# A change to a kernel

A Trainium2 kernel in Tile. Each change is traced through the code before it is run; then its result is given, and at the end why.

## The inputs

From the reference program:

~~~python
D_MODEL = 1024
BATCH = 1
SEQ = 1024
DEPTH = 2
CHUNK = 64
Q_BLOCK = 128
N_MIXERS = 2
N_A_LAYERS = (DEPTH + 1) // 2
N_B_LAYERS = DEPTH // 2
FOX_HEADS = 16
FOX_HEAD_DIM = D_MODEL // FOX_HEADS
GLA_HEADS = 4
GLA_DK = D_MODEL // 2
GLA_DV = D_MODEL
GLA_HK = GLA_DK // GLA_HEADS
GLA_HV = GLA_DV // GLA_HEADS
GLA_RANK = 16
GLA_TAU = 16.0
FFN_HIDDEN = int(math.ceil(8 * D_MODEL / 3 / 256) * 256)
N_MOD = 6
EPS = 1e-6
kernel_name = "fox_gla_adaln_hybrid_trunk"
_drawn_inputs = setup_inputs
def setup_inputs(seed: int = 0) -> dict:
    key = jax.random.key(seed)
    ks = jax.random.split(key, 20)
    f32 = jnp.float32
    def nrm(k, shape, fan_in, mult=1.0):
        return jax.random.normal(k, shape, f32) * (mult * fan_in ** -0.5)
    D = D_MODEL
    fox_cols = 3 * D + FOX_HEADS
    gla_cols = 2 * GLA_DK + 2 * GLA_DV + GLA_RANK
    return {
        "x": jax.random.normal(ks[0], (BATCH, SEQ, D), f32),
        "c": jax.random.normal(ks[1], (BATCH, D), f32),
        "ada_w": nrm(ks[2], (DEPTH, D, N_MOD * D), D, 0.5),
        "ada_b": 0.01 * jax.random.normal(ks[3], (DEPTH, N_MOD * D), f32),
        "norm1_g": 1.0 + 0.02 * jax.random.normal(ks[4], (DEPTH, D), f32),
        "norm2_g": 1.0 + 0.02 * jax.random.normal(ks[5], (DEPTH, D), f32),
        "ffn_w_in": nrm(ks[6], (DEPTH, D, 2 * FFN_HIDDEN), D),
        "ffn_w_out": nrm(ks[7], (DEPTH, FFN_HIDDEN, D), FFN_HIDDEN),
        "fox_w_in": nrm(ks[8], (N_A_LAYERS, D, fox_cols), D),
        "fox_b_f": jax.random.uniform(ks[9], (N_A_LAYERS, FOX_HEADS), f32, 1.0, 4.0),
        "fox_w_out": nrm(ks[10], (N_A_LAYERS, D, D), D),
        "gla_w_in": nrm(ks[11], (N_B_LAYERS, D, gla_cols), D),
        "gla_w_a2": nrm(ks[12], (N_B_LAYERS, GLA_RANK, GLA_DK), GLA_RANK),
        "gla_b_a": 0.1 * jax.random.normal(ks[13], (N_B_LAYERS, GLA_DK), f32),
        "gla_g_o": 1.0 + 0.02 * jax.random.normal(ks[14], (N_B_LAYERS, GLA_DV), f32),
        "gla_w_out": nrm(ks[15], (N_B_LAYERS, GLA_DV, D), GLA_DV),
        "final_g": 1.0 + 0.02 * jax.random.normal(ks[16], (D,), f32),
    }
def setup_inputs(seed=0):
    import zlib
    import numpy as np
    out = dict(_drawn_inputs(seed))
    spreads = {}
    factors = {'ada_b': 3.433,
     'norm1_g': 6.463,
     'norm2_g': 6.647,
     'gla_b_a': 5.56,
     'gla_g_o': 8.0,
     'final_g': 2.865}
    for name, (base, spread) in spreads.items():
        noise = np.random.default_rng([zlib.crc32(name.encode()), seed]).standard_normal(out[name].shape)
        drawn = base * np.exp(spread * noise) if base else spread * noise
        out[name] = __import__('jax').numpy.asarray(drawn.astype(out[name].dtype))
    for name, factor in factors.items():
        out[name] = (out[name] * factor).astype(out[name].dtype)
    return out
~~~

## The kernel

This version passes the check below. Parts that the changes do not touch are left out, as marked.

~~~python
from collections import deque
from contextlib import ExitStack, contextmanager
import concourse.bass as bass
import concourse.tile as tile
from concourse import mybir
from concourse._compat import with_exitstack
from concourse.masks import make_identity
F32 = mybir.dt.float32
FR = mybir.dt.float32r
BF16 = mybir.dt.bfloat16
I32 = mybir.dt.int32
AF = mybir.ActivationFunctionType
ALU = mybir.AluOpType
P = 128
S = 1024
# ... lines 16 to 22 left out
NB = S // (2 * CH)
EPS = 1e-6
NSLOT = 54
class Ring:
# ... lines 27 to 30 left out
    def __call__(self, shape, dtype, name):
        s = self.q.popleft()
        self.q.append(s)
# ... lines 34 to 39 left out
def trunk(ctx, tc, x, c, ada_w, ada_b, norm1_g, norm2_g, ffn_w_in, ffn_w_out,
# ... lines 41 to 46 left out
    big = ctx.enter_context(tc.tile_pool(name="big", bufs=1))
# ... lines 48 to 50 left out
    def ps_rings(*counts):
        r, i = [], 0
        for n in counts:
            r.append(Ring(psp, [f"b{j}" for j in range(i, i + n)]))
# ... lines 55 to 63 left out
    class Views:
        def __init__(self, slots, n, shape, nm, dtype=F32):
            self.v = []
            for s in slots:
                t = big.tile([P, n] + shape, dtype, tag=s, name=f"{nm}_{s}")
# ... lines 69 to 85 left out
    ENG = {"P": mybir.EngineType.PE, "D": mybir.EngineType.DVE, "A": mybir.EngineType.Activation,
           "G": mybir.EngineType.Pool, "S": mybir.EngineType.SP}
    def in_order(n):
        last = {}
        for i in nc.cur_bb.bb.instructions[n:]:
            for e, t in ENG.items():
# ... lines 92 to 96 left out
    def weave(a, ta, b, tb, lags=None):
# ... lines 98 to 101 left out
        while a_on or b_on:
            n = len(bb)
            if a_on and (not b_on or ca * tb <= cb * ta):
# ... lines 105 to 107 left out
                for e, h in hist.items():
                    new = [i for i in bb[n:] if i.engine == ENG[e]]
                    h.append(new[-1] if new else h[-1] if h else None)
            else:
# ... lines 112 to 114 left out
                for e, h in hist.items():
# ... lines 116 to 143 left out
    def enter_ffn():
        sl = list(ws.q)
        opr_["r"], opr_["sg"] = Ring(big, sl[:6]), sl[6:]
# ... lines 147 to 151 left out
        opr_["x"] = Views(list(wr.q), 2, [HALF], "xv").v
    def enter_out():
        sl = list(ws.q)
        opr_["r"], opr_["sg"] = Ring(big, sl[2:]), sl[:2]
        opr_["n"] = [0, 0]
        opr_["x"] = Views(list(wr.q), 2, [HALF], "xv").v
        opr_["a"] = opr_["x"] + Views(sl[:2], 2, [HALF], "wa").v
# ... lines 159 to 167 left out
    def leave_ffn():
        if opr_:
            ws.q = deque(opr_["sg"] + list(opr_["r"].q))
            opr_.clear()
    def load_w(src, name, ws=ws, later=False):
        srcs = src if isinstance(src, tuple) else (src,)
        kk, m = srcs[0].shape[0] // P, sum(s_.shape[1] for s_ in srcs)
        raw = wr([P, kk, m], F32, name)
        c0 = 0
        for s_ in srcs:
            nc.sync.dma_start(raw[:, :, c0:c0 + s_.shape[1]], s_.rearrange("(k p) m -> p k m", p=P))
            c0 += s_.shape[1]
        leave_ffn()
        w = Pair(ws([P, kk, m], FR, name + "h"), ws([P, kk, m], FR, name + "l"))
# ... lines 182 to 201 left out
    def behind_one(e, at):
# ... lines 203 to 205 left out
        for i in bb[n:]:
            if i.engine == ENG[e]:
                tc.add_manual_dep(i, at.name, mybir.DependencyInfo(
                    mybir.DependencyClass.NoSync, mybir.DependencyReason.DATA), reason="order")
    @contextmanager
    def behind_all():
# ... lines 212 to 214 left out
        for i in bb[n:]:
            for e, at in split_after.items():
                if i.engine == ENG[e]:
                    tc.add_manual_dep(i, at.name, mybir.DependencyInfo(
                        mybir.DependencyClass.NoSync, mybir.DependencyReason.DATA), reason="order")
    def load_w16(src, name, ws=ws, later=False):
        raw = wr([P, 8, 16], F32, name)
        nc.sync.dma_start(raw, src.rearrange("(k p) m -> p k m", p=P))
        w = ws([P, 8, P], FR, name)
# ... lines 224 to 237 left out
    class Weights:
# ... lines 239 to 242 left out
        def next(self):
            while self.loads and len(self.got) < self.depth:
                f, *a = self.loads.popleft()
                self.got.append(f(*a))
            return self.got.popleft()
# ... lines 248 to 252 left out
        cs = hsl(hf)
# ... lines 254 to 273 left out
    take = lambda n: [fr.popleft() for _ in range(n)]
# ... lines 275 to 286 left out
    bank = lambda i, shape, nm: psp.tile(shape, F32, tag=f"b{i}", name=nm)
# ... lines 288 to 391 left out
    def ada_steps(l, j, acc, raw_of, nt, ahead):
        steps, got = deque(range(32 // nt)), deque()
        def load():
            if not steps:
                return
            n = steps.popleft()
            raw = raw_of([P, nt * 256], F32, f"ada{l}{j}{n}").rearrange("p (t c) -> p t c", t=nt)
            ada_load(raw, l, j, n, nt)
            got.append(raw)
        for _ in range(ahead):
            load()
        for n in range(32 // nt):
# ... lines 404 to 406 left out
            raw = got.popleft()
# ... lines 408 to 422 left out
    class Pace:
        def __init__(self):
            self.q = deque()
            self.at = 0.0
        def __call__(self, t):
            self.at += t
            while self.q and self.at >= 0:
                w = next(self.q[0], None)
                if w is None:
                    self.q.popleft()
                else:
                    self.at -= w
            if not self.q:
                self.at = 0.0
# ... lines 437 to 440 left out
    def ada1_queue(js, acc, raws_):
        r = Cycle(raws_)
        for j in js:
            ada1.q.append(ada_steps(1, j, acc, r, 2, len(raws_) - 1))
# ... lines 445 to 451 left out
    def new_h(nm):
        return [Pair(big.tile([P, S], FR, tag=H_SL[2 * k], name=f"{nm}h{k}"),
                     big.tile([P, S], FR, tag=H_SL[2 * k + 1], name=f"{nm}l{k}")) for k in range(8)]
# ... lines 455 to 462 left out
        cs = slice(4 * hf, 4 * hf + 4)
# ... lines 464 to 504 left out
    xT_d = tc.dram_tile([8, P, S], F32, name="xT_d")
# ... lines 506 to 524 left out
    def h_rb():
# ... lines 526 to 528 left out
        rbs.append(rb)
    def rb_copy():
        t = big.tile([P, HALF], F32, tag=rb_sl, name="rbs")
        nc.scalar.copy(t, rbs[0])
        rbs.append(t)
# ... lines 534 to 550 left out
    def first_acc(hf):
        return [(w, bank(3 * hf + i, [P, HALF], f"{nm}s{hf}"))
                for i, (nm, w) in enumerate((("f", wf), ("q", wq0), ("k", wk0)))]
# ... lines 554 to 569 left out
    def rms_cols(ss, nm, psr, n=4):
        ss.sums(psr)
        sp = ss.sp
        sp_ins.append(last_ins())
        rs = sm.tile([P, n], F32, tag="rs", name=f"rs{nm}")
        nc.vector.tensor_scalar(rs, sp, 1.0 / D, EPS, op0=ALU.mult, op1=ALU.add)
        nc.gpsimd.tensor_tensor(rs, rs, mhalf[:, 0:n], op=ALU.pow)
        root_ins.update(D=last_of("D"), G=last_of("G"))
        return rs
    def rms_rows(ss, nm, psr):
        return rms_spread(rms_cols(ss, nm, psr), nm, psr)
    def rms_spread(rs, nm, psr):
        rb = psr([P, HALF], F32, f"rb{nm}")
        for t in range(4):
            nc.tensor.matmul(rb[:, psl(t)], rs[:, t:t + 1].to_broadcast([P, P]), ident, start=True, stop=True)
        rb_ins.append(last_ins())
        return rb
    def norm_half(xs, ss, hs, l, hf, psr, tmp, rest=None):
        rb = rms_rows(ss, f"{l}0{hf}", psr)
        gates = [(SPM, sp_ins[-1]), (RBM, last_ins())]
        cs = hsl(hf)
# ... lines 591 to 593 left out
                nc.scalar.activation(hi, y, AF.Identity, bias=mcol(l, 0, k))
                nc.vector.scalar_tensor_tensor(lo, y, mcol(l, 0, k), hi.bitcast(F32),
                                               op0=ALU.add, op1=ALU.subtract)
            else:
                nc.scalar.activation(y, y, AF.Identity, scale=acol(l, 0, k), bias=mcol(l, 0, k))
                nc.scalar.copy(hi, y)
                nc.gpsimd.tensor_sub(lo, y, hi.bitcast(F32))
        for k in range(8):
            y = tmp()
            if k % 2 == 0:
                nc.vector.scalar_tensor_tensor(y, xs[k][:, cs], acol(l, 0, k), rb, op0=ALU.mult, op1=ALU.mult)
            else:
                nc.vector.tensor_mul(y, xs[k][:, cs], rb)
            if rest is not None and k > 4:
                rest.append(lambda k=k, y=y: parts(k, y))
            else:
                parts(k, y)
        return gates
    class SumSq:
        def __init__(self, v, hf, late, one=True):
            w = slice(256 * (hf % 2), 256 * (hf % 2) + 256) if hf > 1 else slice(0, HALF)
            self.v = [v[i][:, w] for i in ((1, 3, 2, 5, 7, 6, 3, 4) if hf else range(8))]
            self.late = late
            self.n, self.done = (2 if hf > 1 else 4), 0
            self.roots = [self.v[0]] + ([] if one else self.v[6:] if hf > 1 else self.v[6:7])
        def sums(self, psr, upto=None):
            if not self.done:
                self.sp = psr([P, self.n], F32, "sp")
            upto = len(self.roots) if upto is None else upto
            for i in range(self.done, upto):
                for t in range(self.n):
                    nc.tensor.matmul(self.sp[:, t:t + 1], self.roots[i][:, psl(t)], ones, start=i == 0 and t == 0,
                                     stop=i == len(self.roots) - 1 and t == self.n - 1)
                if i < len(self.roots) - 1:
                    self.ahead = last_ins()
            self.done = upto
        def __call__(self, m, xk):
            v = self.v
            nc.scalar.activation(v[m], xk, AF.Square)
            if self.late == 0:
                if 0 < m < 9 - len(self.roots):
                    nc.vector.tensor_add(v[0], v[0], v[m])
                return
            if m > 4 and self.late == LATE1:
                if m == 5:
                    nc.vector.tensor_add(v[4], v[4], v[5])
                    nc.vector.tensor_add(v[0], v[0], v[4])
                elif len(self.roots) == 1:
                    nc.vector.tensor_add(v[0], v[0], v[m])
                elif m == 7:
                    nc.vector.tensor_add(v[6], v[6], v[7])
                return
            d = 1
            while m & d:
                (nc.gpsimd if d == 1 and m < 4 else nc.vector).tensor_add(v[m - 2 * d + 1], v[m - 2 * d + 1], v[m - d + 1])
                d *= 2
    class SumFew(SumSq):
        def __init__(self, v, hf):
            w = slice(256 * (hf % 2), 256 * (hf % 2) + 256) if hf > 1 else slice(0, HALF)
            a = [v[i][:, w] for i in ((1, 2, 3, 0) if hf else range(4))]
            self.v = [a[0]] + [a[1 + i % 3] for i in range(7)]
            self.n, self.done = (2 if hf > 1 else 4), 0
            self.roots = [a[0]] + {0: [], 1: [self.v[6]], 2: [], 3: self.v[6:]}[hf]
        def __call__(self, m, xk):
            v = self.v
            nc.scalar.activation(v[m], xk, AF.Square)
            if 0 < m < 8 - (0 if len(self.roots) == 1 else 2):
                nc.vector.tensor_add(v[0], v[0], v[m])
            elif m == 7 and len(self.roots) == 2:
                nc.vector.tensor_add(v[6], v[6], v[7])
    fr = deque(fl)
    vring = Ring(big, take(8))
    qk_free = deque(take(8) + s1_sl)
    qk_all = list(qk_free)
    cumr = Ring(big, take(2))
    lpr = Ring(big, take(3))
    ptr = Ring(big, take(4))
    otr = Ring(big, take(2))
    assert not fr
    sr, tr, orr, pj = ps_rings(2, 3, 1, 2)
# ... lines 674 to 690 stand in the diff
        nc.scalar.mul(QA[0:64, cs], ps[0:64, :], SC)
        nc.scalar.mul(QB[64:128, cs], ps[64:128, :], SC)
        nc.vector.scalar_tensor_tensor(QA[64:128, cs], ps[0:64, :], SC, QA[0:64, cs].bitcast(F32),
                                       op0=ALU.mult, op1=ALU.subtract)
        nc.vector.scalar_tensor_tensor(QB[0:64, cs], ps[64:128, :], SC, QB[64:128, cs].bitcast(F32),
                                       op0=ALU.mult, op1=ALU.subtract)
# ... lines 697 to 704 stand in the diff
        nc.scalar.copy(KB[0:64, cs], ps[64:128, :])
        nc.vector.tensor_sub(KLA[0:64, cs], ps[0:64, :], KA[0:64, cs].bitcast(F32))
        nc.vector.tensor_sub(KLB[64:128, cs], ps[64:128, :], KB[64:128, cs].bitcast(F32))
    def w_loads(wmat, lo, w=P):
        return [(load_w, wmat[:, lo:lo + w], f"w{lo}_")]
    def v_loads(wmat, lo):
        return [(load_w, wmat[psl(k0, 4), lo:lo + 256], f"wv{lo}_{k0}") for k0 in (0, 4)]
    def out_loads(wmat, k0, kc):
        mw = 1024 // kc
        return [(load_w, wmat[psl(k0, kc), m0:m0 + mw], f"wo{k0}_{m0}") for m0 in range(0, D, mw)]
    NPR = NFH // 2
    ODS = (3, 4, 4)
    OD, OC = ODS[0], len(ODS)
    OAT = [sum(ODS[:c_]) for c_ in range(OC)]
    def is_raw(nm_, i):
        return nm_ in ("T3", "T4")
    GROUPS = [(kind, i) for i in range(NPR) for kind in (0, 1)]
    OGROUPS = [(2 + c_, i) for c_ in range(OC) for i in range(4)]
    def op_tile(shape, nm):
        return opr_["r"]([P, 2] + shape, FR, nm)
    def as_pair(t):
        return Pair(t[:, 0], t[:, 1])
    def depth(gr):
        return 4 if gr[0] < 2 else ODS[gr[0] - 2]
    def op_raw(l, gr, abs_, ring=0):
        if not opr_:
            enter_ffn()
        n = depth(gr)
        c0 = (gr[0] * FH if gr[0] < 2 else 0) + gr[1] * 2 * P
        k0 = 0 if gr[0] < 2 else 2 * OAT[gr[0] - 2]
        w = (ffn_w_in if gr[0] < 2 else ffn_w_out)[l]
        for ab in abs_:
            r = raw_view(ring)[:, 0:n * P].rearrange("p (k m) -> p k m", k=n)
            c1 = c0 + ab[0] * P
            if gr[0] < 2:
                src = w[psl(k0 + n * ab[1], n), c1:c1 + P].rearrange("(k p) m -> p k m", p=P)
            else:
                src = w[psl(k0, 2 * n), c1:c1 + P].rearrange("(k h p) m -> h p k m", h=2, p=P)[ab[1]]
            nc.sync.dma_start(r, src)
            raws.setdefault(gr, {})[ab] = r
    def op_block(l, gr, ab, *after):
        t = op_tile([depth(gr), P], f"o{l}{gr[0]}{gr[1]}{ab[0]}{ab[-1]}")
        split(t[:, 0], t[:, 1], raws[gr][ab])
        for a in after:
            op_raw(l, *a)
        return as_pair(t)
    def op_sums(l, gr, *after):
        r = raws[gr]
        a11, a21, a22 = r[A11], r[A21], r[A22]
        n = depth(gr)
        s1 = opr_["s1"][:, 0:n * P].rearrange("p (k m) -> p k m", k=n)
        r["s"] = s1
        nc.gpsimd.tensor_add(s1, a21, a22)
        nc.gpsimd.tensor_sub(a21, a11, a21)
        nc.gpsimd.tensor_sub(a11, s1, a11)
        t = op_tile([n, P], f"o{l}{gr[0]}{gr[1]}s")
        split(t[:, 0], t[:, 1], s1)
        for a in after:
            op_raw(l, *a)
        return as_pair(t)
    def make_s4(gr):
        r = raws[gr]
        nc.gpsimd.tensor_sub(r[A12], r[A12], r[A11])
    def op_s2(l, gr):
        w = op_block(l, gr, A11)
        r = raws[gr]
        nc.gpsimd.tensor_sub(r["s"], r[A11], r[A12])
        return w
    def op_s24(l, gr):
        w = op_block(l, gr, A11)
        make_s4(gr)
        return w
    def op_a12(l, gr):
        w = op_block(l, gr, A12)
        make_s4(gr)
        return w
    def op_first(l, gr, ab, *loads):
        for a in loads:
            op_raw(l, *a)
        return op_block(l, gr, ab)
# ... lines 785 to 789 left out
    def ow_sums(g, ring):
# ... lines 791 to 803 left out
        for nms, r in (((7, 5), raw[1]), ((6, 3), raw[0])):
            d = tc.dram_tile([P, 2, 4, P], F32, name=f"ow{g}{nms[0]}")
            nc.sync.dma_start(d, r)
            ow_d.update({(nm_, g): d[:, j] for j, nm_ in enumerate(nms)})
# ... lines 808 to 828 left out
    def ffn_loads(l):
# ... lines 830 to 836 left out
        for a, n in zip(gs, gs[1:] + [None]):
# ... lines 838 to 870 left out
    zt = lpr([16, S], F32, "zt")
    nbf = cst.tile([16, 1], F32, name="nbf")
    nc.vector.tensor_scalar(nbf, bf, -1.0, None, op0=ALU.mult)
    ze = lpr([16, S], F32, "ze")
    cum = lpr([16, S], F32, "cum")
# ... lines 876 to 879 left out
        cs = hsl(hf)
# ... lines 881 to 891 left out
    def v_split(g, tp, ps):
        v = vring([P, 2, 4, 2, 64], FR, f"v{g}{tp}")
        parts = v.rearrange("p t h a d -> p (t h) a d")
        split(parts[:, :, 0, :], parts[:, :, 1, :], ps.rearrange("p t (h d) -> p (t h) d", h=4))
        vts[g].append(v)
    cums = {}
    def load_cum(h):
        if h < 16:
            cums[h] = cumr([P, S], F32, f"cum{h}")
# ... lines 901 to 1000 left out
    for n, (d, hf) in enumerate(rest0):
# ... lines 1002 to 1013 left out
        for p_ in steps.get(n, ()):
# ... lines 1015 to 1062 left out
    def scores(u):
        p, a, g = u
        t = qkt[p]
        Qs, K1, KL = (t["QA"], t["KA"], t["KLA"]) if a == 0 else (t["QB"], t["KB"], t["KLB"])
# ... lines 1067 to 1074 left out
        for qi in range(2):
# ... lines 1076 to 1078 left out
            for n_, (k0, k1) in enumerate(zip(cuts, cuts[1:])):
# ... lines 1080 to 1098 left out
    def outputs(u, lps):
# ... lines 1100 to 1104 left out
        def trans(b):
# ... lines 1106 to 1114 left out
            pt = ptr([P, 2, 4, P], FR, f"pt{p}{a}{g}{b}")
            split(pt[:, 0, 0:n, :], pt[:, 1, 0:n, :], tp[:, 0:n, :])
            pts.append(pt)
# ... lines 1118 to 1145 left out
    def finish(u, lps):
        p, a, g = u
        if (a, g) == (0, ORDER[0]):
            oTs[p] = otr([P, S], F32, f"oT{p}")
# ... lines 1150 to 1166 left out
                elif i == 3:
                    load_far(h + 1)
                    load_cum(h + 2)
                if p:
                    ada0p(0.8)
                if pending[0] is not None:
                    yield from finish(*pending[0])
                pending[0] = (u, lps)
        if p == 7:
            yield from finish(*pending[0])
    def chain(*gs):
        for g in gs:
            yield from g
    acc0 = acc_r([P, 2, HALF], F32, "acc0")
    ada0p.q.append(ada_pool(0, 5, acc0[:, 0, 256:512], acc0[:, 1]))
    acc0 = acc0[:, 0, 0:256]
    for j in (2, 3, 4):
        ada0.q.append(ada_steps(0, j, acc0, wr, 4, 0))
    run(v_half(0, 0, gates_end))
    q_evac(accs[1][1][1], qkt[0], 1)
    k_evac(accs[1][2][1], qkt[0], 1)
    run(v_half(0, 1, lambda: split_after.update((e, last_of(e)) for e in "ADG")))
    in_order(begin)
    v_last = last_of("D")
    mask_last(0)
    mask_near(0)
    mask_far()
    for p in range(7):
        parts = [qk_proj(p + 1, 0), qk_proj(p + 1, 1)]
        if p < 6:
            parts.insert(1, v_half(p // 2 + 1, p % 2))
        weave(attention(p), 23.0, chain(*parts), 31.0 if p < 6 else 20.8, LAGS)
    ada0.flush()
    ada0p.flush()
    def dump(name, tiles):
        if name in dbg:
            for k in range(8):
                nc.sync.dma_start(dbg[name][k], tiles[k])
    def dump_d(name, src):
        if name in dbg:
            for k in range(8):
                t_ = wr([P, S], F32, f"dump{name}{k}")
                nc.sync.dma_start(t_, src[k])
                nc.sync.dma_start(dbg[name][k], t_)
    def reload_h(src_d, hs, k, nm):
        raw = wr([P, S], F32, f"{nm}{k}")
        nc.sync.dma_start(raw, src_d[k])
        split(hs[k].hi, hs[k].lo, raw)
    def out_chunk(k0, kc, hs, xs, l, j, nm, halves, after=None, before=None, mt=2, behind=None):
        for m in range(8):
            if before is not None:
                yield from before(m)
            if m % mt == 0:
                wt = feed.next()
            ms = psl(m % mt)
            for hf in halves:
                cs = hsl(hf)
                ps = pj([P, width(hf)], F32, f"{nm}{k0}{m}{hf}p")
                for k in range(kc):
                    with ExitStack() as es:
                        for m_, ins in behind or ():
                            if m >= m_ and k == 0:
                                es.enter_context(tc.issue_after(ins))
                        mm3(ps, wt.hi[:, k, ms], wt.lo[:, k, ms], hs[k0 + k].hi[:, cs], hs[k0 + k].lo[:, cs],
                            k == 0, k == kc - 1)
                    yield 0.65
                nc.vector.scalar_tensor_tensor(xs[m][:, cs], ps, mcol(l, j, m), xs[m][:, cs],
                                               op0=ALU.mult, op1=ALU.add)
                if after is not None:
                    after(m, hf)
    def last_chunk(k0, kc, hs, xs, l, j, nm, v, norm, mt=2, each=None, meanwhile=None, one=True):
        behind = None
        for hf in (0, 2, 3) if each else (0, 1):
            sq = SumSq(v, hf, (0 if each else LATE1) if hf else 8, one and hf < 3 or not hf)
            def after(m, h_, sq=sq):
                sq(m, xs[m][:, hsl(h_)])
                if each:
                    each(m, h_)
                if meanwhile:
                    meanwhile()
# ... lines 1247 to 1253 stand in the diff
    def fox_tail():
        for k in range(4):
            reload_h(oT_d, oh, k, "or")
        nc.sync.dma_start(xs[0], xT_d[0])
        def ahead(k):
            if 3 <= k < 6:
                reload_h(oT_d, oh, k + 1, "or")
            if k < 7:
                nc.sync.dma_start(xs[k + 1], xT_d[k + 1])
            yield 0.01
        yield from out_chunk(0, 4, oh, xs, 0, 2, "fo", (0, 1), before=ahead)
    weave(attention(7), 27.0, fox_tail(), 36.0, LAGS)
    split(oh[7].hi, oh[7].lo, oTs[7])
    dump_d("oT", oT_d)
    ws.q.extend(list(lpr.q)[:2])
    rest = [s_ for s_ in fl if s_ not in x_slots and s_ not in wr.q and s_ not in ws.q]
    early = [s_ for s_ in rest if s_ in list(vring.q) + qk_all + list(cumr.q)]
    rest = early + [s_ for s_ in rest if s_ not in early] + acc_sl + [s_ for s_ in s1_sl if s_ not in x_slots]
    def ffn_slots(sl):
        assert len(sl) == 19
        ex_sl[:] = sl[16:]
        return {"to": sl[0:4], "b": sl[4:12], "hid": sl[12:16]}
    class Group:
        def __init__(self, kind, i):
            self.kind, self.i = kind, i
    def ffn(l, oh, xs, slots, nm, mid, norm_end, each=None, blocks=None):
        nonlocal pj, pin
        pj, psr = ps_rings(6, 2)
        b = {}
        def block(name, sl):
            b[name] = [big.tile([P, 2, HALF], FR, tag=sl[k], name=f"{name}{l}{k}") for k in range(4)]
        hi = lambda t: t[:, 0]
        lo = lambda t: t[:, 1]
        sv = lambda: Views(slots["to"], 2, [HALF], f"ss{l}").v
        if blocks:
            ss0, sv = blocks[0](sv)
        else:
            sv = sv()
        block("B11", slots["b"][0:4])
        block("B21", slots["b"][4:8])
        yav = Views(slots["hid"], 2, [HALF], f"ya{l}")
        ya = [yav() for _ in range(8)]
        ss1 = []
        sh = lambda k: mcol(l, 3, k)
        ds = sm.tile([P, 4], F32, tag="ds", name=f"ds{l}")
        nc.vector.tensor_sub(ds, modc[:, l, 3, 4:8], modc[:, l, 3, 0:4])
        def normed(y, k, hf, rb):
            nc.vector.scalar_tensor_tensor(y, xs[k][:, hsl(hf)], acol(l, 1, k), rb, op0=ALU.mult, op1=ALU.mult)
        def split_t(t, y, shift=None):
            if shift is None:
                nc.scalar.copy(hi(t), y)
                nc.vector.tensor_sub(lo(t), y, hi(t).bitcast(F32))
            else:
                nc.scalar.activation(hi(t), y, AF.Identity, bias=shift)
                nc.vector.scalar_tensor_tensor(lo(t), y, shift, hi(t).bitcast(F32), op0=ALU.add, op1=ALU.subtract)
        def norm(hf, ss):
            if hf == 1:
                ss1.append(ss)
                return
            rb = rms_rows(ss, f"{l}10", psr)
            gates = [(SPM, sp_ins[-1]), (RBM, last_ins())]
            for k in range(8):
                normed(ya[k], k, 0, rb)
                split_t((b["B11"] + b["B21"])[k], ya[k], sh(k))
            return gates
        if blocks:
            norm(1, blocks[1](sv, norm(0, ss0)))
            pj.q.rotate(2)
        else:
            last_chunk(4, 4, oh, xs, l, 2, nm, sv, norm, one=False)
        dump(f"xa{l}", xs)
        sg = opr_["sg"]
        x_sp = tc.dram_tile([8, P, S], F32, name=f"x_sp{l}")
        for k in range(8):
            nc.sync.dma_start(x_sp[k], xs[k])
        sgt = {}
        def gate_view(i, key):
            if i % 2:
                return xs[key[0]][:, hsl(key[1])]
            if key[0] not in sgt:
                sgt[key[0]] = Views(sg[key[0]:key[0] + 1], 2, [HALF], f"sg{l}{key[0]}").v
            return sgt[key[0]][key[1]]
        hb = Cycle([xs[k].bitcast(FR).rearrange("p (a b) -> p a b", a=2) for k in range(2, 6)])
# ... lines 1337 to 1351 left out
        def tick():
            n_late[0] += 1
            while late and late[0][0] <= n_late[0]:
                late.popleft()[1]()
        def defer(n, f):
            late.append((max(n_late[0] + n, late[-1][0] if late else 0), f))
# ... lines 1358 to 1360 left out
        def hid_done(i, key):
            end = i >= OAT[-1]
            v = {nm_: gate_view(i, k_) for k_, nm_ in BN[end].items()}
# ... lines 1364 to 1366 left out
            got[i] = got.get(i, 0) + 1
# ... lines 1368 to 1407 left out
        pin = Ring(psp, list(pj.q))
        gs = [Group(*g) for g in GROUPS]
        wgs = [[[None, None], [None, None]] for _ in range(2)]
        def plain_tile(kind, m, hf, after=(), steps=()):
            wg = wgs[kind]
            ps = pin([P, HALF], F32, f"p{l}")
            for k in range(8):
# ... lines 1415 to 1423 left out
                if k in dict(steps):
                    at = last_ins()
                    with tc.issue_after(at):
# ... lines 1427 to 1434 left out
        def spread():
            r1.append(rms_spread(r1[0], f"{l}11", psr))
        r1 = []
        plain_tile(0, 0, 0)
        plain_tile(0, 1, 0, (), ((KS[0], lambda: ss1[0].sums(psr, 1)),
                                 (KS[1], lambda: r1.append(rms_cols(ss1[0], f"{l}11", psr))),
# ... lines 1441 to 1449 left out
        def second_half(rb):
            y = y12 + y22
            lows = []
            for k in range(8 + 6):
# ... lines 1454 to 1457 left out
                if 0 <= k < 8:
                    split_t((B12 + B22)[k], y[k], sh(k))
                    lows.append(last_of("D"))
# ... lines 1461 to 1466 left out
        pin.q.extend(psr.q)
# ... lines 1468 to 1480 left out
        bk = list(pin.q)
# ... lines 1482 to 1486 left out
        late_raw = Cycle(list(tmpv) + [opr_["u"][0]])
# ... lines 1488 to 1494 left out
        assert len(sg) == 2 and len(tsl) == 30 and all(len(a) == 7 * n for a, n in zip(SL, ODS))
        def part(c_):
# ... lines 1497 to 1499 left out
            order = list(range(7 * n_k)) if c_ else list(FIRST)
# ... lines 1501 to 1503 left out
            at = lambda n: (nms[n // n_k], n % n_k)
            def fetch(dst, src):
                with tc.issue_after(pre[0]) if pre else ExitStack():
                    nc.sync.dma_start(dst, src)
                if c_ == OC - 1:
                    pre[:] = [last_of("S")]
            def load_raw(n):
                nm_, k = at(n)
# ... lines 1512 to 1515 left out
            for j, n in enumerate(order):
                nm_, k = at(n)
                t = tiles[nm_][k] = big.tile([P, 2, HALF], FR, tag=SL[c_][n], name=f"{nm_}o{l}{c_}{k}")
# ... lines 1519 to 1561 left out
        bk = list(pin.q) + list(pj.q)
# ... lines 1563 to 1565 left out
            zs[i] = big.tile([P, 2, HALF], F32, tag=slots["to"][i], name=f"z{l}{i}")
        UPTO = ([0, 12, 15, 18, 21, 24, 27], [4, 7, 11, 13, 14, 14, 16])
        for c_ in range(OC - 1):
# ... lines 1569 to 1571 left out
            for i in range(4):
# ... lines 1573 to 1575 left out
                def p_(j):
                    ps = prod(feed.next(), o[c_][ONAMES[j]])
                    if i < 3:
                        at = 7 * i + j + 1
                        advance(at * 9 // 21 if not last else sum(at >= a for a in (6, 11, 14, 20)))
                    else:
                        advance(UPTO[c_][j])
                    if last and j == (2 if i < 3 else 4):
                        if i == 3:
                            sv.extend(Views(sb[0:2], 2, [HALF], f"se{l}").v)
# ... lines 1586 to 1614 left out
                if i == 3:
                    ends.extend(gates_)
# ... lines 1617 to 1642 left out
        def meanwhile(g, n):
# ... lines 1644 to 1647 left out
            if ends:
                ends.popleft()()
# ... lines 1650 to 1689 left out
    def norm_mixer(hf, ss, tmp):
        if not hs1:
            hs1.extend(new_h("h1"))
# ... lines 1693 to 1695 left out
        if hf:
            marks.update(root_ins)
            norm_end.append(last_of("A"))
# ... lines 1699 to 1701 left out
    def mid(*js):
        v = Views(slots["hid"], 2, [HALF], f"ad{js[0]}").v
        ada1_queue(js, v[0][:, 0:256], v[1:4])
        ada1.at -= 20.0
# ... lines 1706 to 1709 left out
    split_after.update(marks)
    dump("xb0", xs)
    x_d = tc.dram_tile([8, P, S], F32, name="x_d")
# ... lines 1713 to 1735 left out
    og_d = tc.dram_tile([8, P, S], F32, name="og_d")
# ... lines 1737 to 1743 left out
    S_t = big.tile([P, 2, 2, 256], FR, tag=s_slot, name="S_t")
# ... lines 1745 to 1749 left out
    w2t = big.tile([P, 512], FR, tag=wslot, name="w2t")
    aT = big.tile([P, S], FR, tag=aslot, name="aT")
# ... lines 1752 to 1759 left out
        cs = hsl(hf)
# ... lines 1761 to 1764 left out
    def gv_first(t, wv, after=()):
        if t % 2 == 0:
            vt.append(vr([P, 2, 2, 256], FR, f"gvt0{t}"))
# ... lines 1768 to 1778 left out
    def gv_body(h, wv, tp, sums):
# ... lines 1780 to 1784 left out
        v = vr([P, 2, 2, 256], FR, f"gvt{h}{tp}")
        split(v[:, 0], v[:, 1], ps)
        return v
    def gate_tiles(h):
        return Tr([P, S], F32, f"b16_{h}"), Tr([P, S], F32, f"t2_{h}")
# ... lines 1790 to 1801 left out
    def gate_body(h, bt=None):
# ... lines 1803 to 1815 left out
        ei = Tr([P, S], F32, f"ei{h}")
# ... lines 1817 to 1820 left out
    def head_front(h, b16, t2, ei, nmid, sums):
        wk = feed.next()
        kin = Pair(kir([P, S], FR, f"kih{h}"), kir([P, S], FR, f"kil{h}"))
# ... lines 1824 to 1838 left out
        qt = [Pair(qr([P, S], FR, f"gq{h}{i}h"), qr([P, S], FR, f"gq{h}{i}l")) for i in range(2)]
        for hf in range(2):
# ... lines 1841 to 1844 left out
            for t, f in zip(qt, (ei, b16)):
# ... lines 1846 to 1851 left out
    def head_back(h, kin, qt, t2, dec, vt, gs, need):
        qb, qs = qt
        kd = Pair(kdr([P, 8, P], FR, f"kdh{h}"), kdr([P, 8, P], FR, f"kdl{h}"))
# ... lines 1855 to 1859 left out
        def intra(g):
            ap = atr([P, 4, P], F32, f"at{h}{g}")
# ... lines 1862 to 1867 left out
            ahl = athl([P, 2, 4, P], FR, f"ahl{h}{g}")
            split(ahl[:, 0], ahl[:, 1], az)
            return ahl
        st = {"S": None, "sp": None}
        def state(n):
# ... lines 1873 to 1878 left out
            else:
                nc.vector.scalar_tensor_tensor(Sn, st["S"], dec[:, n:n + 1], kv, op0=ALU.mult, op1=ALU.add)
            st["S"] = Sn
# ... lines 1882 to 1897 left out
        for g in range(2):
# ... lines 1899 to 1904 left out
            for half in range(2):
# ... lines 1906 to 1926 left out
                on_last.update((e, last_of(e)) for e in "AD")
# ... lines 1928 to 1944 left out
    split_after.update(marks)
    gvr = Ring(psp, list(pj.q) + list(opr.q))
# ... lines 1947 to 1953 left out
    split_after.update((e, last_of(e)) for e in "AD")
# ... lines 1955 to 1957 left out
    split_after.update(marks)
    with tc.issue_after(rb_ins[-1]):
        gs = [gsr([P, S], F32, f"gs0{i}") for i in range(2)]
# ... lines 1961 to 1990 left out
    T_SL.update({(nm_, j): H_SL[o_ + j] for nm_, o_ in (("T4", 0), ("T1", 4), ("B21", 12)) for j in range(4)})
    T_SL.update({("B11", j): H_SL[(j + 2) % 4] for j in range(4)})
# ... lines 1993 to 1997 left out
    def ob_split(nm_, j, y):
        t = ob[nm_][j] = big.tile([P, 2, HALF], FR, tag=T_SL[(nm_, j)], name=f"go{nm_}{j}")
        split(t[:, 0], t[:, 1], y)
    def og_load(k, sl):
        og_t[k] = big.tile([P, S], F32, tag=sl, name=f"og{k}_{sl}")
# ... lines 2003 to 2023 left out
    for h in range(4):
# ... lines 2025 to 2027 left out
        if h:
            gs = [gsr([P, S], F32, f"gs{h}{i}") for i in range(2)]
# ... lines 2030 to 2049 left out
    def load_x1(k):
        xs[k] = big.tile([P, S], F32, tag=x_slots[k], name=f"x1_{k}")
# ... lines 2052 to 2060 left out
    def out_blocks(views):
        og_t.update({k: gtile[k] for k in (6, 7)})
# ... lines 2063 to 2076 left out
        split_after.update(on_last)
# ... lines 2078 to 2135 left out
        ends_.extend(pa)
        return sq, sv
    ends_ = []
    def out_ends(sv, behind):
        sq = SumSq(sv, 1, LATE1, False)
        for n in range(8):
            g = n % 4
            ps = ends_[g] if n > 3 else bank(4 + g % 2, [P, HALF], f"od{g}")
            with ExitStack() as es:
                for n_, ins in zip(OUT_N, (i for _, i in behind)):
# ... lines 2146 to 2158 left out
    def final_norm(hf, ss, tmp):
        n = width(hf) // P
        rs = rms_cols(ss, f"f{hf}", pin, n)
        ring = Ring(psp, list(pin.q) + list(pj.q)) if hf == 3 else pin
# ... lines 2163 to 2188 left out
def kernel(**inputs):
# ... lines 2190 to 2196 left out
    for name in _INS:
        a = _np.ascontiguousarray(inputs[name])
        arrays[f"in_{name}_dram"] = a
        args.append(nc.dram_tensor(f"in_{name}_dram", a.shape, _mybir.dt.from_np(a.dtype), kind="ExternalInput").ap())
    for i, (shape, dtype) in enumerate(_OUTS):
        dt = _mybir.dt.from_np(_np.dtype(dtype))
        args.append(nc.dram_tensor(f"out_{i}_dram", shape, dt, kind="ExternalOutput").ap())
# ... lines 2204 to 2208 left out
~~~

## The check

Each version is built for the chip and then run in the instruction-level simulator with its race detector on. The run must end, and the outputs must be finite and agree with the reference within bounds. A version can fail by a data race, a semaphore race, a deadlock, NaN or inf, wrong values, a read of memory that it has not written, or a refusal by the build. The simulator fills memory that was never written with NaN and refuses most reads of bytes that still belong to an earlier tile. Tile gives a tile its slot at its first write; tiles of one tag take their slots in the order in which the code first writes them, while other ready work may be reordered; a deadlock over slots is found when the kernel is built.

## Change 1, to the kernel above

~~~diff
--- before.py
+++ after.py
@@ -674,17 +674,22 @@
     cum_d = tc.dram_tile([16, S], F32, name="cum_d")
     oT_d = tc.dram_tile([8, P, S], F32, name="oT_d")
     SC = -(64 ** -0.5)
-    qk_at = {}
+    qk_at, kl, kl_sl = {}, {}, []
     def qk_tiles(p):
-        at = {nm: qk_free.popleft() for nm in ("QA", "QB", "KA")}
+        at = {nm: qk_free.popleft() for nm in ("QA", "QB")}
         if p:
             before = qk_at.pop(p - 1)
-            at.update(zip(("KB", "KLA", "KLB"), (before[nm] for nm in ("QA", "KA", "KLA"))))
-            qk_free.extend(before[nm] for nm in ("QB", "KB", "KLB"))
+            at.update(KA=before["QA"], KB=before["KA"])
+            qk_free.extend(before[nm] for nm in ("QB", "KB"))
         else:
-            at.update({nm: qk_free.popleft() for nm in ("KB", "KLA", "KLB")})
+            at.update({nm: qk_free.popleft() for nm in ("KA", "KB")})
+        new = {0: ("KLA", "KLB"), 1: ("KLC",)}.get(p, ())
+        for nm in new:
+            kl_sl.append(qk_free.popleft())
+            kl[nm] = big.tile([P, S], FR, tag=kl_sl[-1], name=nm)
         qk_at[p] = at
-        return {nm: big.tile([P, S], FR, tag=sl, name=f"{nm}{p}") for nm, sl in at.items()}
+        t = {nm: big.tile([P, S], FR, tag=sl, name=f"{nm}{p}") for nm, sl in at.items()}
+        return t | {"KLA": kl["KLA"], "KLB": kl["KLC" if p % 2 else "KLB"], "zero": [(kl[nm], nm != "KLA") for nm in new]}
     def q_evac(ps, t, hf):
         cs = hsl(hf)
         QA, QB = t["QA"], t["QB"]
@@ -697,8 +702,6 @@
     def k_evac(ps, t, hf):
         cs = hsl(hf)
         KA, KB, KLA, KLB = t["KA"], t["KB"], t["KLA"], t["KLB"]
-        nc.gpsimd.memset(KLA[64:128, cs].bitcast(F32), 0.0)
-        nc.gpsimd.memset(KLB[0:64, cs].bitcast(F32), 0.0)
         nc.scalar.copy(KA[0:64, cs], ps[0:64, :])
         nc.scalar.copy(KB[64:128, cs], ps[64:128, :])
         nc.scalar.copy(KA[64:128, cs], ps[0:64, :])
@@ -1247,7 +1250,7 @@
             run(out_chunk(k0, kc, hs, xs, l, j, f"{nm}{hf}", (hf,), after,
                           mt=mt, behind=behind))
             behind = norm(hf, sq)
-    idle = [s_ for s_ in list(vring.q)[:4] + list(qk_free)[:3]]
+    idle = [s_ for s_ in list(vring.q)[:4] + list(qk_free)[:2] + kl_sl[1:2]]
     oh = new_h("oh")
     x_slots = idle + [list(otr.q)[-1]]
     xs = [big.tile([P, S], F32, tag=x_slots[k], name=f"x0_{k}") for k in range(8)]
~~~

### Trace

**Step 1. The hunks.**
- Hunk 1 (`qk_tiles`): adds `kl` and `kl_sl`. The per-pair slot map shrinks from six names to QA, QB, KA, KB. KLA and KLB are created once at p=0 and KLC at p=1, each `[P, S]` FR on a slot from `qk_free`. KLA is shared by all pairs, and `t["KLB"]` is KLC for odd p and KLB for even p. A new key `"zero"` lists (tile, flag) for the new tiles.
- Hunk 2 (`k_evac`): removes the two GpSimd memsets of `KLA[64:128, cs]` and `KLB[0:64, cs]`.
- Hunk 3 (`idle`): takes two slots of `qk_free` in place of three, plus `kl_sl[1:2]`. These become the `x_slots` tags of `xs`.

**Step 2. Does `qk_free` run dry?** `qk_free = deque(take(8) + s1_sl)`. The size of `s1_sl` is left out.
- Old code: pops 6 at p=0, then pops 3 at p=1 before any return, so the queue holds at least 9. Call them s0..s8.
- p=0: QA=s0, QB=s1, KA=s2, KB=s3, KLA=s4, KLB=s5. Free: s6, s7, s8.
- p=1: QA=s6, QB=s7, KA=s0, KB=s2. s1 and s3 return, and KLC pops s8. Free: s1, s3.
- p=2: QA=s1, QB=s3, KA=s6, KB=s0. Free: s7, s2.
- Every later trip pops two and returns two, so p=7 leaves two free with nine slots.

The queue never empties, and `[:2]` finds two entries. `kl_sl` is [s4, s5, s8].

**Step 3. Slot reuse among the rotating tiles.** KA of pair p takes the slot of QA of pair p−1, as KB did before. KB of pair p takes the slot of KA of pair p−1. The `qk_proj(p + 1, ·)` writes are woven with `attention(p)`, so KA and KB of p+1 can be written only after the head-0 reads of pair p release their slots (`Qs, K1, KL = (t["QA"], t["KA"], t["KLA"]) if a == 0`). The old code put the same condition on KB, KLA and KLB, which took QA, KA and KLA of the pair before, all head-0 tiles. The new map waits on a subset of those releases, so it adds no wait on a head-1 tile. QA and QB of p+1 take the slots of QB and KB of p−1, whose attention was traced a trip earlier. No cycle over slots appears in the printed lines.

**Step 4. The shared KLA tile.** Each pair previously had its own tile object, and a slot release kept readers apart from the next writer. Now `nc.vector.tensor_sub(KLA[0:64, cs], ps[0:64, :], KA[0:64, cs].bitcast(F32))` for pair p+1 rewrites the tile that `scores` reads for (p, a=0). Dependencies follow trace order, so no race arises, but a head-0 read of pair p traced after that write would see pair p+1's low parts. The weave position of `k_evac` is in lines left out. The old assignment of `before["KLA"]` to the next pair's KLB suggests the head-0 reads come first, but it does not prove trace order. This stays open as a possible wrong value.

**Step 5. KLB and KLC.** Pair 0 uses KLB, pair 1 KLC, pair 2 KLB, and pair 7 KLC. Pair p+1 writes the tile that pair p does not read. The last readers of that tile are from pair p−1; a pending `finish` of that pair touches `oTs` in its printed lines and no K tile. The parity in `kl["KLC" if p % 2 else "KLB"]` closes this suspicion.

**Step 6. Who writes the halves that the memsets wrote?**
- The printed writes after the change are `tensor_sub(KLA[0:64, cs], ...)` and `tensor_sub(KLB[64:128, cs], ...)`.
- Partitions 64..127 of KLA and partitions 0..63 of KLB and KLC lose their only printed writer.
- The replacement `"zero"` is built in `qk_tiles`, with flag False for KLA and True for KLB and KLC, matching which half is meant.
- The diff has three hunks and none reads `t["zero"]`. The key is new with this change, so the unchanged lines, left out or not, have no consumer written for it.

No instruction zeroes those 64 partitions × 1024 columns in any of the three tiles.

**Step 7. Are those halves read?** The matmul lines of `scores` are left out, so the layout must decide.
- QA holds the high part of q in partitions 0..63 and the low part in 64..127, by `scalar_tensor_tensor(QA[64:128, cs], ps[0:64, :], SC, ...)`.
- KA holds the high part of k in both halves (`nc.scalar.copy(KA[64:128, cs], ps[0:64, :])`), so Qs against K1 over 128 rows gives hi·hi + lo·hi.
- KLA holds the low part of k in 0..63, opposite q's high part. A zero in 64..127 cancels q's low part in a 128-row contraction, leaving hi·lo.
- QB and KLB mirror this with the halves exchanged.

The passing code spent two memsets per half on exactly these regions, and the new `"zero"` list names them again. Both fit a read of KL over all 128 partitions. The Trainium skill, page "TensorE: Matmul & The Clock Gate", states that a single K=32 matmul takes the same time as K=128, which fits padding in place of slicing. The first `scores` call, p=0 and a=0, therefore reads `KLA[64:128]` with no write under that name.

**Step 8. What those bytes hold.** s4 comes from `take(8)` of `fr = deque(fl)`. Whether an earlier phase used it is in lines left out. If an earlier tile held the slot, the simulator refuses the read as belonging to that tile. The kernel recycles its 54 slots heavily (the prologue uses `take` on the same kind of list, and `qk_free` itself includes `s1_sl`), which favours that case. If the slot was untouched, the bytes are never-written memory, which is either flagged at the read or enters the scores as NaN. KLC on s8, an `s1_sl` slot when the queue holds nine, fails similarly at p=1.

**Step 9. Waits removed with the memsets.** The first write of each KL tile is now the VectorE `tensor_sub`, which takes the slot. Tile derives its waits from the accesses that remain, so no explicit semaphore goes missing.

**Step 10. `idle`.** The count is 4 + 2 + 1 = 7, plus `otr`, giving 8 `x_slots`. `kl_sl[1]` is KLB's s5, last read by pair 6; `attention(7)` uses KLA and KLC. The two free slots held QB and KB of pair 6. An `xs` tile can take s5 without waiting on pair 7, so this hunk is sound.

**Step 11. Weighing.** The missing zero fill is met on every schedule, at the first score matmul of pair 0 that reads KLA, given the full-partition read inferred in step 7. The possible order fault of step 4 would come later and show only as values. Steps 2, 3 and 10 found no ground for a build refusal or a slot deadlock. The forecast is a refused read of the unwritten half of KLA, with NaN as the second possibility.

Verdict before the run: it reads memory that it has not written, or goes out of bounds (chance of passing: 4 in 100).

### Result

The version read memory that it had not written, or went out of bounds.

~~~text
RuntimeError: Attempt to read data for sbuf tensor KLA_201 (id: 72) accessed memory that's potentially conflicting with
  - adas30_s39_13_320 (line 35, id: 86)
~~~

## Trying a fix

Step 6 found this: nothing consumes `t["zero"]`. `KLA_201` (id 72) has no writer for partitions 64..127, so a read reaches bytes of `adas30_s39_13_320` (line 35, id 86). `k_evac` must zero each listed half once, by column half; KLB and KLC need it too.

~~~diff
--- before.py
+++ after.py
@@ -703,4 +703,7 @@
         cs = hsl(hf)
         KA, KB, KLA, KLB = t["KA"], t["KB"], t["KLA"], t["KLB"]
+        for z, low in t["zero"]:
+            zp = slice(0, 64) if low else slice(64, 128)
+            nc.gpsimd.memset(z[zp, cs].bitcast(F32), 0.0)
         nc.scalar.copy(KA[0:64, cs], ps[0:64, :])
         nc.scalar.copy(KB[64:128, cs], ps[64:128, :])
~~~

Both `hf` calls cover all 1024 columns of the missing half in KLA, KLB and KLC; later pairs write only the other half, so the zeros last. No slot or byte is added, and pair 0 regains its old memsets. The remaining risk is step 4: the shared KLA may be rewritten in trace order before a head-0 read of the preceding pair, which would now show as wrong values. Chance of passing: 85 in 100.

The patched version passed the check.

The run confirms the fill: with the halves of KLA, KLB and KLC zeroed in `k_evac`, the check passes in the simulator; the patched version was not run on a chip. The patch cures the fault and keeps the shared tiles and the one-time fill, giving up no part of the change. That both `hf` calls cover all columns rested partly on left-out calls. No run tested the `idle` hunk alone.

## Why change 1 failed

The rule comes from the message and the check: most reads of bytes that still belong to an earlier tile are refused, and this one was. Before the change, `nc.gpsimd.memset(KLA[64:128, cs].bitcast(F32), 0.0)` protected this read. The message does not name the reader; it is likely the matmul in `scores`.

A chip would be harmed too (not run). The Trainium skill, page "TensorE: Matmul & The Clock Gate", gives a matmul as `lhsT.T @ rhs`, so with the 128-row contraction inferred in step 7, stale rows of KLA would multiply q's low part in `QA[64:128, cs]` and enter the scores.

The trace in hindsight. Steps 6 and 7 decided it and hold. One sentence of step 2, "The queue never empties", is false as worded: with nine slots, `qk_free` does empty for a moment at each trip from p=2 on, when QA and QB take its last two slots before `qk_free.extend` returns two. No pop meets an empty queue, so the step's conclusion holds.

Step 7 inferred the read from the layout, since the matmuls of `scores` are left out; the message on KLA bears it out. Step 8 could not see the slot's history; the message settles it as an earlier tile's bytes, not NaN. Step 2 assumed nine slots, `s1_sl` being unprinted; the build went through, which speaks against a refusal or slot deadlock from steps 2, 3 and 10. The shared KLA of step 4 stands unchanged in the patched version and gave no wrong values in the simulator.

To carry over. When a per-trip zero fill is replaced by tiles that persist across trips, find the instruction that now performs the one-time fill. A new list of tiles to zero does nothing until some line of the change reads it.
